# A change to a kernel

A Trainium2 kernel in raw Bass. Each change is traced through the code before it is run; then its result is given, and at the end why.

## The inputs

From the reference program:

~~~python
D_MODEL = 1024
BATCH = 1
SEQ = 256
DEPTH = 1
MEM_LEN = 256
W_A = D_MODEL
A_CONV = 3
W_B = D_MODEL
B_CONV = 31
X_HEADS = 4
X_HEAD_DIM = D_MODEL // X_HEADS
W_X = X_HEADS * X_HEAD_DIM
N_BRANCH = 3
N_IN = 3 * W_A + 2 * W_B + W_X + N_BRANCH * D_MODEL
SPLITS = [W_A, 2 * W_A, 3 * W_A, 3 * W_A + 2 * W_B, 3 * W_A + 2 * W_B + W_X]
N_GROUPS = 4
EXPERTS_PER_GROUP = 8
N_EXPERTS = N_GROUPS * EXPERTS_PER_GROUP
TOP_K_IN_GROUP = 2
D_FF_EXPERT = D_MODEL // 2
EPS = 1e-6
kernel_name = "hybrid_gated_conv_xattn_hmoe"
_drawn_inputs = setup_inputs
def setup_inputs(seed: int = 0) -> dict:
    key = jax.random.key(seed)
    ks = jax.random.split(key, 26)
    f32 = jnp.float32
    nrm = lambda k, shape, scale: jax.random.normal(k, shape, f32) * scale
    L, D = DEPTH, D_MODEL
    return {
        "x": nrm(ks[0], (BATCH, SEQ, D), 1.0),
        "mem": nrm(ks[1], (BATCH, MEM_LEN, D), 1.0),
        "mix_norm_g": 1.0 + nrm(ks[2], (L, D), 0.02),
        "mem_norm_g": 1.0 + nrm(ks[3], (L, D), 0.02),
        "w_in": nrm(ks[4], (L, D, N_IN), D ** -0.5),
        "b_gate": nrm(ks[5], (L, N_BRANCH * D), 0.02),
        "conv_a_w": nrm(ks[6], (L, A_CONV, W_A), A_CONV ** -0.5),
        "w_out_a": nrm(ks[7], (L, W_A, D), W_A ** -0.5),
        "b_glu": nrm(ks[8], (L, 2 * W_B), 0.02),
        "conv_b_w": nrm(ks[9], (L, B_CONV, W_B), B_CONV ** -0.5),
        "conv_b_b": nrm(ks[10], (L, W_B), 0.02),
        "ln_b_g": 1.0 + nrm(ks[11], (L, W_B), 0.02),
        "ln_b_b": nrm(ks[12], (L, W_B), 0.02),
        "w_out_b": nrm(ks[13], (L, W_B, D), W_B ** -0.5),
        "b_out_b": nrm(ks[14], (L, D), 0.02),
        "w_kv": nrm(ks[15], (L, D, 2 * W_X), D ** -0.5),
        "w_out_x": nrm(ks[16], (L, W_X, D), W_X ** -0.5),
        "w_o": nrm(ks[17], (L, D, D), D ** -0.5),
        "ffn_norm_g": 1.0 + nrm(ks[18], (L, D), 0.02),
        "w_group": nrm(ks[19], (L, D, N_GROUPS), D ** -0.5),
        "b_group": nrm(ks[20], (L, N_GROUPS), 0.01),
        "w_router": nrm(ks[21], (L, D, N_EXPERTS), D ** -0.5),
        "b_router": nrm(ks[22], (L, N_EXPERTS), 0.01),
        "w_gate_up": nrm(ks[23], (L, N_EXPERTS, D, 2 * D_FF_EXPERT), D ** -0.5),
        "w_down": nrm(ks[24], (L, N_EXPERTS, D_FF_EXPERT, D), D_FF_EXPERT ** -0.5),
        "final_norm_g": 1.0 + nrm(ks[25], (D,), 0.02),
    }
def setup_inputs(seed=0):
    import zlib
    import numpy as np
    out = dict(_drawn_inputs(seed))
    spreads = {}
    factors = {'mem_norm_g': 8.0,
     'b_gate': 5.542,
     'b_glu': 2.888,
     'conv_b_b': 2.955,
     'ln_b_g': 28.153,
     'ln_b_b': 24.594,
     'b_out_b': 19.254,
     'b_group': 50.04,
     'b_router': 36.1,
     'final_norm_g': 7.851,
     'ffn_norm_g': 6.869}
    for name, (base, spread) in spreads.items():
        noise = np.random.default_rng([zlib.crc32(name.encode()), seed]).standard_normal(out[name].shape)
        drawn = base * np.exp(spread * noise) if base else spread * noise
        out[name] = jnp.asarray(drawn.astype(out[name].dtype))
    for name, factor in factors.items():
        out[name] = (out[name] * factor).astype(out[name].dtype)
    return out
~~~

## The kernel

This version passes the check below. Parts that the changes do not touch are left out, as marked.

~~~python
import concourse.bass as bass
from concourse import mybir
from contextlib import ExitStack
D = 1024
T = 256
P = 128
KT = D // P
TT = T // P
HEADS = 4
HEAD_DIM = D // HEADS
TAPS_A = 3
TAPS_B = 31
GROUPS = 4
EPG = 8
E = GROUPS * EPG
FF = 512
EPS = 1e-6
SLOTS = 64
MAX_ROUNDS = T // SLOTS
PAIRS = E // 2
PER = 4
TURNS = PAIRS // PER
PAIR_UNITS = 6
TURN_UNITS = PER * PAIR_UNITS
# ... lines 25 to 30 stand in the diff
ABOVE = 4.0 * BIG
TAKEN = -4.0 * BIG
TOP = 8
PAD_E = 6
PAD_G = 7
ROUTE_COLS = PAD_E + E + GROUPS + PAD_G
WEIGHT_COLS = 9
PUT_AT = 12
COL = {}
# ... lines 40 to 61 left out
N_UNITS = len(UNITS)
DENSE = 2 * N_UNITS
# ... lines 64 to 71 left out
bf16 = mybir.dt.bfloat16
i32 = mybir.dt.int32
ACT = mybir.ActivationFunctionType
ALU = mybir.AluOpType
AX = mybir.AxisListType
def hybrid_moe_kernel(nc, x, mem, w_dense, w_experts, w_route, cols, rows, consts, out):
    ctx = ExitStack()
    with ctx:
        base = (nc.sbuf_base + 63) // 64 * 64
# ... lines 81 to 87 stand in the diff
        v_sb = at("v_sb", 72 * KB, [TT, D])
        qT = at("qT", 80 * KB, [KT, T])
        probsT = at("probsT", 80 * KB, [HEADS, TT, T])
        mem_sb = at("mem_sb", 88 * KB, [TT, D])
        probs = at("probs", 88 * KB, [HEADS, TT, T])
        A0 = 144 * KB
        inA = at("inA", A0, [2, KT, T], r32)
        z_parts = at("z_parts", A0 + 16 * KB, [3, TT, D], bf16)
        inB = at("inB", A0 + 16 * KB, [2, KT, T], r32)
        ffn_row = at("ffn_row", A0 + 28 * KB, [D])
        xeT = at("xeT", A0, [2, KT, 2, SLOTS])
        B0 = A0 + 32 * KB
        a_mid = at("a_mid", B0, [KT, T])
        merged = at("merged", B0, [KT, T])
        x2 = at("x2", B0, [TT, D])
        gate = at("gate", B0 + 8 * KB, [KT, T])
        zT = at("zT", B0 + 8 * KB, [KT, T])
        conv = at("conv", B0 + 16 * KB, [KT, T])
        x_again = at("x_again", B0 + 16 * KB, [TT, D])
        u_sb = at("u_sb", B0 + 24 * KB, [KT, T])
# ... lines 108 to 113 stand in the diff
        gu_sb = at("gu_sb", B0 + 24 * KB, [2 * FF])
        x3 = at("x3", B0 + 24 * KB, [TT, D])
        S0 = B0 + 32 * KB
        pick2 = at("pick2", S0, [2, TT, 3 * SLOTS], bf16)
        ident_bf = at("ident_bf", S0 + 2 * KB, [P], bf16)
        fold2 = at("fold2", S0 + 2 * KB + 256, [2, SLOTS])
        put_parts = at("put_parts", S0 + 2 * KB + 768, [2, PUT_AT + T], r32)
        put = put_parts[:, :, PUT_AT:PUT_AT + T]
        route = at("route", S0 + 2 * KB + 256, [704])
# ... lines 123 to 125 left out
        ln_mean = at("ln_mean", S0 + 2 * KB, [T])
# ... lines 127 to 140 left out
        stat = at("stat", S6, [24])
        slot_sums = at("slot_sums", S6 + 96, [2, 3])
        loops = at("loops", S6 + 128, [2], i32)
        either_bf = at("either_bf", S6 + 192, [TT, PAIRS], bf16)
        before_bf = at("before_bf", S6 + 256, [P], bf16)
        ones_bf = at("ones_bf", S6 + 512, [P], bf16)
        ps = ctx.enter_context(nc.psum_tensor("ps", [P, 8, 512], f32))
        def c_(name):
            return cst[:, CST[name][0]:CST[name][1]]
        ident, ones, before, fold = c_("ident"), c_("ones"), c_("before"), c_("fold")
        def vec(name, c, k=0):
            a = COL[name] + k * KT + c
            return col[:, a:a + 1]
        def sem(name):
            return ctx.enter_context(nc.semaphore(name))
# ... lines 156 to 162 stand in the diff
        wr_loaded, ffn_loaded, final_loaded, xagain_loaded = map(sem, ("wr_loaded", "ffn_loaded", "final_loaded", "xagain_loaded"))
        fill_ready = sem("fill_ready")
        x_tile_loaded = [sem("x_tile0_loaded"), sem("x_tile1_loaded")]
        sumsq, meansq, root, scaled, xT_turned, x_hi, x_lo = map(sem, ("sumsq", "meansq", "root", "scaled", "xT_turned", "x_hi", "x_lo"))
        memT_turned, mem_hi, mem_lo = map(sem, ("memT_turned", "mem_hi", "mem_lo"))
        glu_value, glu_gate, u_ready = map(sem, ("glu_value", "glu_gate", "u_ready"))
        a_value, a_cv, a_prod, a_hi, a_lo = map(sem, ("a_value", "a_cv", "a_prod", "a_hi", "a_lo"))
        gate_made, merged_a, merged_x, merged_all, merged_hi, merged_lo = map(
            sem, ("gate_made", "merged_a", "merged_x", "merged_all", "merged_hi", "merged_lo"))
        q_made, k_made, v_made = map(sem, ("q_made", "k_made", "v_made"))
        scored, score_max, exps, prob_made, probs_turned, probsT_made, attended, att_hi, att_lo = map(
            sem, ("scored", "score_max", "exps", "prob_made", "probs_turned", "probsT_made", "attended", "att_hi", "att_lo"))
        conv_step, ln_sum, ln_centred, ln_square, ln_sumsq, ln_var, ln_root, ln_scaled, b_silu, b_hi, b_lo = map(
            sem, ("conv_step", "ln_sum", "ln_centred", "ln_square", "ln_sumsq", "ln_var", "ln_root", "ln_scaled", "b_silu", "b_hi", "b_lo"))
        x2_made, z_made, z_part0, z_rest, z_part1, z_part2, zT_turned, zT_made, logits_done = map(
            sem, ("x2_made", "z_made", "z_part0", "z_rest", "z_part1", "z_part2", "zT_turned", "zT_made", "logits_done"))
        route_for_exp, route_exp, member_made, ranked, rank_made = map(
            sem, ("route_for_exp", "route_exp", "member_made", "ranked", "rank_made"))
        pads_set = sem("pads_set")
        loops_made, comb_made = sem("loops_made"), sem("comb_made")
        most_counted = sem("most_counted")
        first_again = sem("first_again")
        unit_used = sem("unit_used")
        pick_made, put_made, gathered, xeT_made = map(sem, ("pick_made", "put_made", "gathered", "xeT_made"))
        gate_out, up_out, slotted, slot_sums_made = map(sem, ("gate_out", "up_out", "slotted", "slot_sums_made"))
        fold2_made, gate_folded, up_folded = map(sem, ("fold2_made", "gate_folded", "up_folded"))
        silu_made, h_made = map(sem, ("silu_made", "h_made"))
        rank_consts, rounds_made, first_gathered, first_xeT_made = map(
            sem, ("rank_consts", "rounds_made", "first_gathered", "first_xeT_made"))
        y_hi_made, y_lo_made, combined = map(sem, ("y_hi_made", "y_lo_made", "combined"))
        sumsq3, out_made, stored = map(sem, ("sumsq3", "out_made", "stored"))
        last_half, last_hi, last_lo, last_down, weighed, last_rstd, out1_made = map(
            sem, ("last_half", "last_hi", "last_lo", "last_down", "weighed", "last_rstd", "out1_made"))
        ident_made, w_o_done, inverses, pool_chain = map(sem, ("ident_made", "w_o_done", "inverses", "pool_chain"))
        dve_chain, warm_ready, warm_used = map(sem, ("dve_chain", "warm_ready", "warm_used"))
        ln_mean_made, ln_rstd_made, conv_summed, squares_summed = map(
            sem, ("ln_mean_made", "ln_rstd_made", "conv_summed", "squares_summed"))
        X2_BANK = (6, 0, 1, 0)
        LOGIT_BANK = (7, 6)
        Y = [ps[:, b, :] for b in range(4)]
        G0, G1 = ps[:, 4, :], ps[:, 5, :]
        DN = [ps[:, 6, :], ps[:, 7, :]]
        def sums(t):
# ... lines 206 to 225 stand in the diff
                        ("e_left", PAD_E + E), ("g_off", GROUPS), ("p_g", 0), ("w1", 0),
                        ("g_exp", GROUPS), ("below", E), ("diff", 0), ("member", E), ("weights", E),
                        ("columns", 3 * PAIRS)):
            size = TT * max(n, 1)
            if name == "below":
                to_exp = route[:, route_at:route_at + TT * (E + 1)]
            R[name] = route[:, route_at:route_at + size]
            if n:
                R[name] = R[name].rearrange("p (t e) -> p t e", e=n)
            route_at += size
        def wide(a, n):
            return a.rearrange("p (t o) -> p t o", o=1).to_broadcast([P, TT, n])
        def gathered_view():
            return ps[:, 6:8, :].rearrange("p a (c x s) -> p (a c) x s", x=2, s=SLOTS)
        FIRST_GATHER = ((0, 2, 4), (2, 4, 6), (4, 8, 7))
        def first_gathered_view(piece):
            c0, c1, bank = FIRST_GATHER[piece]
# ... lines 243 to 245 left out
        def _(sp):
            for t in range(TT):
                sp.dma_start(x_sb[:, t, :], x[t * P:(t + 1) * P, :]).then_inc(x_tile_loaded[t], 16)
            sp.dma_start(cst[:, :], consts).then_inc(cst_loaded, 16)
            sp.dma_start(col[:, :], cols).then_inc(col_loaded, 16)
            for u in range(N_UNITS):
                slot = raw_slot(u)[0]
                if u >= RAW_DENSE:
                    sp.wait_ge(lo_made, 2 * (u - RAW_DENSE) + 2)
                src, dst = w_dense[u], raw[:, slot, :]
                if u == 0:
                    sp.dma_start(dst[:, 0:HALF // 2], src[:, 0:HALF // 2]).then_inc(first_quarter_loaded, 16)
                    sp.dma_start(dst[:, HALF // 2:HALF], src[:, HALF // 2:HALF]).then_inc(second_quarter_loaded, 16)
                    sp.dma_start(dst[:, HALF:UNIT], src[:, HALF:UNIT]).then_inc(raw_loaded[slot], 16)
                elif u == 1:
                    sp.dma_start(dst[:, 0:HALF], src[:, 0:HALF]).then_inc(third_half_loaded, 16)
                    sp.dma_start(dst[:, HALF:UNIT], src[:, HALF:UNIT]).then_inc(raw_loaded[slot], 16)
                else:
                    sp.dma_start(dst, src).then_inc(raw_loaded[slot], 16)
                if u == 1:
# ... lines 266 to 291 stand in the diff
            last_turn = nc.sync.value_load(loops[0:1, 0:1], min_val=TURNS - 1, max_val=MAX_ROUNDS * TURNS - 1)
# ... lines 293 to 304 stand in the diff
                             x3[:, t, g * 512:(g + 1) * 512]).then_inc(stored, 16)
            sp.wait_ge(stored, 16 * 2 * TT)
        @block.gpsimd
        def _(pool):
            for i in range(4):
                pool.wait_ge(glu_value, i + 1)
                pool.wait_ge(glu_gate, i + 1)
                nc.gpsimd.tensor_tensor(u_sb[:, 2 * i:2 * i + 2, :], u_sb[:, 2 * i:2 * i + 2, :],
                                        gate[:, 2 * i:2 * i + 2, :], ALU.mult).then_inc(u_ready, 1)
# ... lines 314 to 341 left out
            pool.wait_ge(most_counted, 1)
# ... lines 343 to 347 left out
            nc.gpsimd.tensor_scalar(loops[:, 0:1], more_turns, float(TURNS - 1), None, ALU.add).then_inc(loops_made, 1)
# ... lines 349 to 357 left out
        def _(act):
            def make_hi(N, slot, loaded, h):
                if N == 2:
                    act.wait_ge(third_half_loaded, 16)
                else:
                    act.wait_ge(raw_loaded[slot], loaded)
                if N >= CONV:
                    act.wait_ge(half_used, N - (CONV - 1))
                return nc.scalar.activation(conv_half(hi, N), raw_half(slot, h), ACT.Copy)
            def dense_hi(N):
                slot, before_ = raw_slot(N // 2)
                make_hi(N, slot, 16 * (before_ + 1), N % 2).then_inc(hi_made, 1)
            act.wait_ge(warm_ready, 1)
            nc.scalar.activation(stat[:, 23:24], stat[:, 23:24], ACT.Sqrt).then_inc(warm_used, 1)
            for t in range(TT):
                act.wait_ge(x_tile_loaded[t], 16)
                nc.scalar.activation(conv[:, 4 * t:4 * t + 4, :].rearrange("p a b -> p (a b)"), x_sb[:, t, :],
                                     ACT.Square, accum_out=stat[:, t:t + 1]).then_inc(sumsq, 1)
                act.wait_ge(meansq, t + 1)
                nc.scalar.activation(stat[:, 6 + t:7 + t], stat[:, 4 + t:5 + t], ACT.Sqrt).then_inc(root, 1)
# ... lines 378 to 385 left out
            def mem_squares():
                act.wait_ge(mem_loaded, 16)
                act.wait_ge(sumsq, 2)
                for t in range(TT):
                    nc.scalar.activation(conv[:, 4 * t:4 * t + 4, :].rearrange("p a b -> p (a b)"), mem_sb[:, t, :],
                                         ACT.Square, accum_out=stat[:, 2 + t:3 + t]).then_inc(sumsq, 1)
                act.wait_ge(meansq, 3)
                nc.scalar.activation(stat[:, 10:12], stat[:, 8:10], ACT.Sqrt).then_inc(root, 1)
# ... lines 394 to 398 left out
            def softmax_exp(h):
                for t in range(TT):
                    act.wait_ge(score_max, h + 1)
                    nc.scalar.activation(probs[:, h, t, :], ps[:, 6 + h % 2, t * T:(t + 1) * T], ACT.Exp,
                                         bias=stat[:, 12 + t + 2 * (h % 2):13 + t + 2 * (h % 2)],
                                         scale=HEAD_DIM ** -0.5,
                                         accum_out=stat[:, 16 + t + 2 * (h % 2):17 + t + 2 * (h % 2)]).then_inc(exps, 1)
# ... lines 406 to 427 left out
            def branch_b_hi():
                act.wait_ge(b_silu, KT)
                act.dma_start(x_again[:, :, :], x.rearrange("(t p) d -> p t d", p=P)).then_inc(xagain_loaded, 16)
                act.wait_ge(half_used, FIRST["out_x"] + 4)
                nc.scalar.activation(inB[:, 0, :, :], u_sb[:, :, :], ACT.Copy).then_inc(b_hi, 1)
            def expert_xeT(i, par):
                act.wait_ge(gathered, i)
                nc.scalar.activation(xeT[:, par, :, :, :], gathered_view(), ACT.Copy).then_inc(xeT_made, 1)
            def x2_square(g, t):
                act.wait_ge(x2_made, 2 * g + t + 1)
                act.wait_ge(sumsq, 4 + 2 * g + t)
                nc.scalar.activation(square_out[:, :], x2[:, t, 512 * g:512 * g + 512], ACT.Square,
                                     accum_out=stat[:, 2 * t + g:2 * t + g + 1]).then_inc(sumsq, 1)
# ... lines 441 to 453 left out
            def warm_root():
                act.wait_ge(warm_used, 1)
                nc.scalar.activation(stat[:, 23:24], stat[:, 23:24], ACT.Sqrt).then_inc(warm_used, 1)
# ... lines 457 to 459 left out
            def load_ffn_row():
                act.wait_ge(half_used, FIRST["w_o"])
                act.dma_start(ffn_row[:, :], rows[0:1, :].to_broadcast([P, D])).then_inc(ffn_loaded, 16)
# ... lines 463 to 476 left out
            for n in range(DENSE):
# ... lines 478 to 482 left out
                if name in ("glu_value", "glu_gate", "gate0", "gate1", "gate2", "a_value", "q", "k"):
                    act.wait_ge(half_used, n + 1)
# ... lines 485 to 514 left out
                elif name == "v" and n % 2 == 1:
                    act.wait_ge(half_used, n + 1)
# ... lines 517 to 538 left out
            nc.scalar.activation(stat[:, 6:8], stat[:, 4:6], ACT.Sqrt).then_inc(root, 1)
# ... lines 540 to 548 left out
            nc.scalar.activation(stat[:, 23:24], stat[:, 23:24], ACT.Silu).then_inc(warm_used, 1)
            for piece, (c0, c1, _) in enumerate(FIRST_GATHER):
                act.wait_ge(first_gathered, piece + 1)
                nc.scalar.activation(xeT[:, 0, c0:c1, :, :], first_gathered_view(piece), ACT.Copy).then_inc(first_xeT_made, 1)
# ... lines 553 to 556 left out
            def y_out(used):
                act.wait_ge(unit_used, used)
# ... lines 559 to 564 left out
            def step(j, r, turn_before=None):
                first = isinstance(j, int)
                last_pair = turn_before is not None and r == PER - 1
                start = first and r == 0
                i, par = PER * j + r, r % 2
# ... lines 570 to 576 left out
                act.wait_ge(unit_used, used(1))
                if not start:
                    act.wait_ge(gate_folded, i)
                nc.scalar.activation(gu_sb[:, 0:FF], G0, ACT.Copy).then_inc(gate_out, 1)
                if start:
                    first_slots_again(0, 0)
                    act.wait_ge(comb_made, 1)
                    act.wait_ge(most_counted, 1)
# ... lines 585 to 588 left out
                nc.scalar.activation(put_parts[:, par, :], G0[:, 0:PUT_AT + T], ACT.Copy).then_inc(put_made, 1)
                slot_folds(i, par)
                act.wait_ge(unit_used, used(3))
                if not start:
                    act.wait_ge(up_folded, i)
                nc.scalar.activation(gu_sb[:, FF:2 * FF], G1, ACT.Copy, scale=slot_sums[:, par, 0:1]).then_inc(up_out, 1)
                act.wait_ge(gate_folded, i + 1)
                nc.scalar.activation(h_sb[:, par, :, :, :].rearrange("p f x s -> p (f x s)"), G0, ACT.Silu).then_inc(silu_made, 1)
# ... lines 597 to 599 left out
            last_turn = nc.scalar.value_load(loops[0:1, 0:1], min_val=TURNS - 1, max_val=MAX_ROUNDS * TURNS - 1)
# ... lines 601 to 607 left out
            for g in range(2):
                act.wait_ge(last_down, g + 1)
                nc.scalar.activation(last_y[:, 0, g * 512:(g + 1) * 512], (G0, G1)[g], ACT.Copy).then_inc(last_hi, 1)
            act.wait_ge(warm_used, 3)
            nc.scalar.activation(stat[:, 23:24], stat[:, 23:24], ACT.Sqrt).then_inc(warm_used, 1)
            act.wait_ge(warm_used, 4)
            def square(t, g):
                act.wait_ge(combined, (TT * PER) * last_turn + (TT * (PER - 1) + 2 * t + g + 1))
                a = t * D + g * 512
                nc.scalar.activation(gate[:, a // T:a // T + 2, :].rearrange("p a b -> p (a b)"), Y[2 * t + g],
                                     ACT.Square, accum_out=stat[:, 2 * t + g:2 * t + g + 1]).then_inc(sumsq3, 1)
            def last_root(t):
                act.wait_ge(meansq, 5 + t)
                nc.scalar.activation(stat[:, 6 + t:7 + t], stat[:, 4 + t:5 + t], ACT.Sqrt).then_inc(root, 1)
            def scaled_first_half(t):
                act.wait_ge(last_rstd, t + 1)
                act.wait_ge(weighed, 2 * t + 1)
# ... lines 625 to 637 left out
        def _(dve):
# ... lines 639 to 659 left out
            for t in range(TT):
                dve.wait_ge(sumsq, t + 1)
                roots[0] += 1
                nc.vector.tensor_scalar(stat[:, 4 + t:5 + t], stat[:, t:t + 1], 1.0 / D, EPS,
                                        ALU.mult, ALU.add).then_inc(meansq, 1)
                dve.wait_ge(root, roots[0])
                link(nc.vector.reciprocal(stat[:, 20 + t:21 + t], stat[:, 6 + t:7 + t]))
                nc.vector.tensor_scalar(x_sb[:, t, :], x_sb[:, t, :], stat[:, 20 + t:21 + t], None,
                                        ALU.mult).then_inc(scaled, 1)
# ... lines 669 to 683 left out
            def mem_scale():
# ... lines 685 to 687 left out
                for t in range(TT):
                    nc.vector.tensor_scalar(mem_sb[:, t, :], mem_sb[:, t, :], stat[:, 22 + t:23 + t], None,
                                            ALU.mult).then_inc(scaled, 1)
# ... lines 691 to 696 left out
            def softmax_max(h):
# ... lines 698 to 703 left out
                nc.vector.tensor_scalar(m, m, HEAD_DIM ** -0.5, None, ALU.mult).then_inc(score_max, 1)
            def softmax_norm(h):
# ... lines 706 to 708 left out
                for t in range(TT):
                    nc.vector.tensor_scalar(probs[:, h, t, :], probs[:, h, t, :], stat[:, s + t:s + t + 1], None,
                                            ALU.mult).then_inc(prob_made, 1)
# ... lines 712 to 718 left out
            def conv_taps(count):
                for s in range(conv_done[0], min(conv_done[0] + count, TAPS_B * KT)):
# ... lines 721 to 726 left out
                    else:
                        dve.wait_ge(conv_step, s - KT + 1)
                        nc.vector.scalar_tensor_tensor(conv[:, c, shift:T], u_sb[:, c, 0:T - shift], w,
                                                       conv[:, c, shift:T], ALU.mult, ALU.add).then_inc(conv_step, 1)
# ... lines 731 to 742 left out
            def ln_centre():
                dve.wait_ge(ln_sum, 1)
                nc.vector.tensor_scalar(ln_mean[:, :], ps[:, 6, 0:T], 1.0 / D, None, ALU.mult).then_inc(ln_mean_made, 1)
# ... lines 746 to 749 left out
            def ln_variance():
                dve.wait_ge(ln_sumsq, 1)
                nc.vector.tensor_scalar(ln_rstd[:, :], ps[:, 7, 0:T], 1.0 / D, EPS, ALU.mult, ALU.add).then_inc(ln_var, 1)
            def ln_scale():
# ... lines 754 to 757 left out
                for h in range(2):
                    nc.vector.tensor_tensor(conv[:, 4 * h:4 * h + 4, :], conv[:, 4 * h:4 * h + 4, :],
                                            all_channels(ln_mean[:, :]), ALU.mult).then_inc(ln_scaled, 1)
# ... lines 761 to 764 left out
            def z_scaled(g, t):
                dve.wait_ge(ffn_loaded, 16)
                dve.wait_ge(x2_made, 2 * g + t + 1)
                half_row = slice(g * 512, (g + 1) * 512)
                nc.vector.tensor_tensor(z_sb[:, t, half_row], x2[:, t, half_row], ffn_row[:, half_row], ALU.mult).then_inc(z_made, 1)
            def z_remainder(g, t):
                dve.wait_ge(z_made, 2 * g + t + 1)
                dve.wait_ge(z_part0, 2 * g + t + 1)
                half_row = slice(g * 512, (g + 1) * 512)
                nc.vector.tensor_tensor(z_sb[:, t, half_row], z_sb[:, t, half_row], z_parts[:, 0, t, half_row],
                                        ALU.subtract).then_inc(z_rest, 1)
            def z_third(g, t):
                dve.wait_ge(z_rest, 2 * g + t + 1)
                dve.wait_ge(z_part1, 2 * g + t + 1)
                half_row = slice(g * 512, (g + 1) * 512)
# ... lines 780 to 796 left out
            for n in range(DENSE):
# ... lines 798 to 802 left out
                if name in ("a_c", "a_b", "out_a", "out_x", "out_b"):
                    dve.wait_ge(half_used, n + 1)
                if name == "a_c":
                    dve.wait_ge(a_value, q4 + 1)
                    nc.vector.tensor_tensor(a_mid[:, two, :], bank2, a_mid[:, two, :], ALU.mult).then_inc(bank_free[b], 1)
                    dve.wait_ge(bank_free[b], n // RING + 1)
                    dve.wait_ge(u_ready, 4)
                    for c in (2 * q4, 2 * q4 + 1):
                        nc.vector.tensor_scalar(gate[:, c, :], a_mid[:, c, :], vec("conv_a", c, TAPS_A - 1), None,
                                                ALU.mult).then_inc(a_cv, 1)
                    for shift in range(1, TAPS_A):
                        for c in (2 * q4, 2 * q4 + 1):
                            dve.wait_ge(a_cv, 2 * TAPS_A * q4 + 2 * (shift - 1) + c % 2 + 1)
                            nc.vector.scalar_tensor_tensor(gate[:, c, shift:T], a_mid[:, c, 0:T - shift],
                                                           vec("conv_a", c, TAPS_A - 1 - shift),
                                                           gate[:, c, shift:T], ALU.mult, ALU.add).then_inc(a_cv, 1)
                elif name == "a_b":
                    dve.wait_ge(a_cv, 2 * TAPS_A * (q4 + 1))
                    nc.vector.tensor_tensor(gate[:, two, :], bank2, gate[:, two, :], ALU.mult).then_inc(a_prod, 1)
                    dve.wait_ge(a_prod, q4 + 1)
                    dve.sem_inc(bank_free[b], 1)
                elif name == "out_a":
                    dve.wait_ge(gate_made, q4 + 1)
                    nc.vector.tensor_tensor(merged[:, two, :], bank2, gate[:, two, :], ALU.mult).then_inc(merged_a, 1)
# ... lines 827 to 842 left out
                elif name == "w_o" and n % 2 == 1:
# ... lines 844 to 846 left out
                    for t in range(TT):
                        if t == 0:
                            dve.wait_ge(w_o_done, g + 1)
                        else:
# ... lines 851 to 855 left out
                            dve.wait_ge(half_used, n + 1)
                        nc.vector.tensor_tensor(x2[:, t, 512 * g:512 * g + 512], ps[:, (n - 1 + t) % RING, :],
                                                x_again[:, t, 512 * g:512 * g + 512], ALU.add).then_inc(x2_made, 1)
# ... lines 859 to 885 left out
            nc.vector.tensor_scalar(stat[:, 4:6], stat[:, 8:10], 1.0 / D, EPS, ALU.mult, ALU.add).then_inc(meansq, 1)
# ... lines 887 to 901 left out
            dve.wait_ge(logits_done, 1)
# ... lines 903 to 920 left out
            nc.vector.tensor_tensor(either_bf[:, :, :], member[:, :, 0:PAIRS], member[:, :, PAIRS:E], ALU.add).then_inc(member_made, 1)
# ... lines 922 to 946 left out
            nc.vector.tensor_reduce(stat[:, 12:13], ps[:, 5, 2 * PAIRS:3 * PAIRS], AX.X, ALU.max).then_inc(most_counted, 1)
# ... lines 948 to 952 left out
            def y_out_lo(count):
                dve.wait_ge(y_hi_made, count)
# ... lines 955 to 957 left out
            def step(j, r, turn_before=None):
                first = isinstance(j, int)
                i, par = PER * j + r, r % 2
# ... lines 961 to 969 left out
                nc.vector.tensor_tensor(h_sb[:, par, :, :, :], h_sb[:, par, :, :, :], up, ALU.mult).then_inc(h_made, 1)
# ... lines 971 to 974 left out
            last_turn = nc.vector.value_load(loops[0:1, 0:1], min_val=TURNS - 1, max_val=MAX_ROUNDS * TURNS - 1)
            turn_before = nc.vector.value_load(loops[0:1, 1:2], min_val=TURNS - 2, max_val=MAX_ROUNDS * TURNS - 2)
            with dve.Fori(1, last_turn) as j:
                for r in range(PER):
                    step(j, r)
            for r in range(PER):
                step(last_turn, r, turn_before)
            y_out_lo(PER * last_turn + (PER - 1))
            for g in range(2):
                dve.wait_ge(last_hi, g + 1)
                half_row = slice(g * 512, (g + 1) * 512)
                nc.vector.tensor_tensor(last_y[:, 1, half_row], (G0, G1)[g], last_y[:, 0, half_row].bitcast(f32),
                                        ALU.subtract).then_inc(last_lo, 1)
            dve.wait_ge(final_loaded, 16)
# ... lines 989 to 995 stand in the diff
                nc.vector.tensor_scalar(stat[:, 4 + t:5 + t], stat[:, 8 + t:9 + t], 1.0 / D, EPS, ALU.mult, ALU.add).then_inc(meansq, 1)
            def last_inverse(t):
                dve.wait_ge(root, 5 + t)
                nc.vector.reciprocal(stat[:, 20 + t:21 + t], stat[:, 6 + t:7 + t]).then_inc(last_rstd, 1)
                dve.wait_ge(last_rstd, t + 1)
            weigh(0, 0)
            mean_square(0)
            weigh(0, 1)
            last_inverse(0)
            weigh(1, 0)
            mean_square(1)
# ... lines 1007 to 1013 stand in the diff
            mm = nc.tensor.matmul
            def fill(count):
                for _ in range(count):
                    mm(ps[:, 3, :], fill_bf[:, 0:P], fill_bf[:, :], start=True, stop=True)
            pe.wait_ge(fill_ready, 1)
            fill(16)
            pe.wait_ge(cst_loaded, 16)
            def turn(dst_bank, src, done):
# ... lines 1022 to 1024 left out
                last.then_inc(done, 1)
# ... lines 1026 to 1033 left out
            def x2_turn(c2):
                pe.wait_ge(x2_made, 2 * (c2 // 2) + 2)
# ... lines 1036 to 1038 left out
            def first_columns(N):
# ... lines 1040 to 1066 left out
                last.then_inc(half_used, 1)
            def columns(N, acts):
# ... lines 1069 to 1075 left out
                last.then_inc(half_used, 1)
            def contraction(N, acts, tile_done=None):
# ... lines 1078 to 1090 left out
                last.then_inc(half_used, 1)
# ... lines 1092 to 1139 left out
            def channel_sum(bank, tile_sum, ready, done):
                pe.wait_ge(ready, 1)
                mm(ps[:, bank, 0:T], ones, tile_sum, start=True, stop=True).then_inc(done, 1)
            def logits(c0, c1):
# ... lines 1144 to 1152 left out
                if c1 == KT:
                    last.then_inc(logits_done, 1)
# ... lines 1155 to 1203 left out
            mm(ps[:, 5, 2 * PAIRS:3 * PAIRS], ones_bf[:, :], either_bf[:, 1, :], start=False, stop=True).then_inc(ranked, 1)
            def first_gather(piece):
                c0, c1, bank = FIRST_GATHER[piece]
                for part_ in range(3):
                    pe.wait_ge((z_part0, z_part1, z_part2)[part_], TT if c1 <= 4 else 2 * TT)
                    for t in range(TT):
                        for c in range(c0, c1):
                            last = mm(ps[:, bank, (c - c0) * 2 * SLOTS:(c - c0 + 1) * 2 * SLOTS],
                                      z_parts[:, part_, t, c * P:(c + 1) * P], pick2[:, 0, t, 0:2 * SLOTS],
                                      start=(part_ == 0 and t == 0 and c == c0), stop=(part_ == 2 and t == TT - 1),
                                      skip_group_check=True)
                last.then_inc(first_gathered, 1)
            def gather(i, par, tiles=range(KT)):
                pe.wait_ge(pick_made, i + 1)
                for c in tiles:
                    dst = ps[:, 6 + c // 4, c % 4 * 2 * SLOTS:(c % 4 + 1) * 2 * SLOTS]
                    for k in range(3 * TT):
                        part_, t = k // TT, k % TT
                        last = mm(dst, z_parts[:, part_, t, c * P:(c + 1) * P],
                                  pick2[:, par, t, 0:2 * SLOTS],
                                  start=(k == 0 and c % 4 == 0), stop=(k == 3 * TT - 1), skip_group_check=True)
# ... lines 1225 to 1249 stand in the diff
                            last.then_inc(done, 1)
                if not done:
                    last.then_inc(unit_used, 1)
            def combine(par, tiles=range(TT)):
                for t in tiles:
                    for g in range(2):
                        for y in (y_hi[:, g * 512:(g + 1) * 512], y_lo[g][:, :]):
                            last = mm(Y[2 * t + g], put[:, par, t * P:(t + 1) * P], y,
                                      start=False, stop=False, skip_group_check=True)
                    last.then_inc(combined, 1)
            pe.wait_ge(pick_made, 1)
            for piece in range(3):
                first_gather(piece)
            def step(j, r, at_pair, turn_before=None):
                first = isinstance(j, int)
                last_pair = turn_before is not None and r == PER - 1
                i, par = PER * j + r, r % 2
                start = first and r == 0
                def gate_up(q, pieces=()):
                    gate_or_up(j, unit_of(r, q, start), q, par, pieces)
                if not start:
# ... lines 1271 to 1291 stand in the diff
                    return pick2[:, par, t, x * SLOTS:(x + 2) * SLOTS]
                for t in range(TT):
                    if start and t == 0:
                        pe.wait_ge(comb_made, 1)
                        pe.wait_ge(ident_made, 1)
                    for x in range(2):
                        mm(G0[:, 0:WEIGHT_COLS], picked(t, x), comb[:, t, at_pair, :].rearrange("p o k -> p (o k)"),
                           start=(t == 0 and x == 0), stop=(t == TT - 1 and x == 1), skip_group_check=True)
                for t in range(TT):
                    for x in range(2):
# ... lines 1302 to 1307 stand in the diff
                for f in range(FF // P):
                    for c in (0, SLOTS):
                        last = mm(G0[c:c + SLOTS, f * 2 * SLOTS:(f + 1) * 2 * SLOTS], gu_sb[:, f * P + c:f * P + c + SLOTS],
                                  fold2[:, :, :].rearrange("p x s -> p (x s)"), start=True, stop=True, skip_group_check=True,
                                  tile_position=(0, c))
                last.then_inc(gate_folded, 1)
                def fold_up():
                    pe.wait_ge(up_out, i + 1)
                    for f in range(FF // P):
                        for c in (0, SLOTS):
                            last = mm(G1[c:c + SLOTS, f * SLOTS:(f + 1) * SLOTS],
                                      gu_sb[:, FF + f * P + c:FF + f * P + c + SLOTS], fold,
# ... lines 1320 to 1330 left out
            for r in range(PER):
                step(0, r, slice(r, r + 1))
            pe.wait_ge(loops_made, 1)
            last_turn = nc.tensor.value_load(loops[0:1, 0:1], min_val=TURNS - 1, max_val=MAX_ROUNDS * TURNS - 1)
            turn_before = nc.tensor.value_load(loops[0:1, 1:2], min_val=TURNS - 2, max_val=MAX_ROUNDS * TURNS - 2)
            with pe.Fori(1, last_turn) as j:
                for r in range(PER):
                    step(j, r, bass.ds(j % TURNS * PER + r, 1))
            for r in range(PER):
                step(last_turn, r, slice(PAIRS - PER + r, PAIRS - PER + r + 1), turn_before)
            pe.wait_ge(h_made, PER * last_turn + PER)
            down(last_turn, unit_of(PER, 0, False), 0, 1, (G0, G1), last_half)
# ... lines 1343 to 1349 stand in the diff
                    pe.wait_ge(last_lo, g + 1)
                    for part_ in range(2):
                        last = mm(Y[2 * t + g], put[:, 1, t * P:(t + 1) * P], last_y[:, part_, g * 512:(g + 1) * 512],
                                  start=False, stop=False, skip_group_check=True)
                    last.then_inc(combined, 1)
def kernel(x, mem, mix_norm_g, mem_norm_g, w_in, b_gate, conv_a_w, w_out_a, b_glu,
           conv_b_w, conv_b_b, ln_b_g, ln_b_b, w_out_b, b_out_b, w_kv, w_out_x, w_o,
           ffn_norm_g, w_group, b_group, w_router, b_router, w_gate_up, w_down, final_norm_g):
# ... lines 1358 to 1377 left out
    gate_up = np.asarray(w_gate_up[0]).reshape(2, PAIRS, KT, P, 2, FF).transpose(1, 4, 0, 3, 2, 5).reshape(PAIRS, 4, P, UNIT)
    down = np.asarray(w_down[0]).reshape(2, PAIRS, FF // P, P, D).transpose(1, 0, 3, 2, 4).reshape(PAIRS, 2, P, UNIT)
    w_experts = np.concatenate([gate_up, down], axis=1)
# ... lines 1381 to 1398 left out
~~~

## The check

Each version is built for the chip and then run in the instruction-level simulator with its race detector on. The run must end, and the outputs must be finite and agree with the reference within bounds. A version can fail by a data race, a semaphore race, a deadlock, NaN or inf, wrong values, a read of memory that it has not written, or a refusal by the build. The simulator fills memory that was never written with NaN and refuses most reads of bytes that still belong to an earlier tile.

## Change 1, to the kernel above

~~~diff
--- before.py
+++ after.py
@@ -25,6 +25,7 @@
 HALF = 2048
 UNIT = 2 * HALF
 RAW = 8
+ONCE = 2
 RAW_DENSE = 4
 CONV = 3
 BIG = 1.0e30
@@ -81,7 +82,7 @@
         def at(name, offset, shape, dt=f32):
             return nc.alloc_sbuf_tensor_at(name, [P] + shape, dt, offset=base + offset)
         KB = 1024
-        raw = at("raw", 0, [RAW, UNIT])
+        raw = at("raw", 0, [RAW + 1, UNIT])
         hi = at("hi", 96 * KB, [CONV, HALF], r32)
         lo = at("lo", 120 * KB, [CONV, HALF], r32)
         kT = at("kT", 64 * KB, [KT, T])
@@ -108,6 +109,7 @@
         x_sb = at("x_sb", B0 + 24 * KB, [TT, D])
         z_sb = at("z_sb", B0 + 24 * KB, [TT, D])
         h_sb = at("h_sb", B0, [2, 4, 2, SLOTS])
+        raw_y = at("raw_y", B0 + 8 * KB, [UNIT])
         y_hi = at("y_hi", B0 + 4 * KB, [D], r32)
         y_lo = [at("y_lo0", A0 + 28 * KB, [FF], r32), at("y_lo1", B0 + 30 * KB, [FF], r32)]
         last_y = at("last_y", A0 + 8 * KB, [2, D], r32)
@@ -156,7 +158,7 @@
         first_quarter_loaded, second_quarter_loaded, third_half_loaded = map(
             sem, ("first_quarter_loaded", "second_quarter_loaded", "third_half_loaded"))
         first_quarter_lo = sem("first_quarter_lo")
-        raw_loaded = [sem(f"raw_loaded{s}") for s in range(RAW)]
+        raw_loaded = [sem(f"raw_loaded{s}") for s in range(RAW + ONCE)]
         hi_made, lo_made, half_used = sem("hi_made"), sem("lo_made"), sem("half_used")
         bank_free = [sem(f"bank_free{b}") for b in range(RING)]
         mem_loaded, cst_loaded, col_loaded = map(sem, ("mem_loaded", "cst_loaded", "col_loaded"))
@@ -206,20 +208,32 @@
             return ps[:, 2 * t:2 * t + 2, :].rearrange("p a b -> p (a b)")
         def raw_slot(u):
             return (u + 2) % RAW_DENSE, u // RAW_DENSE
-        RAW_BASE = [0] * RAW
+        RAW_BASE = [0] * (RAW + ONCE)
         for u in range(N_UNITS):
             RAW_BASE[raw_slot(u)[0]] += 1
-        def expert_slot(m):
-            return (4, 5, 0, 1, 2, 3, 6, 7)[m % RAW]
+        RING_ORDER = (4, 5, 0, 1, 2, 3, 6, 7)
+        def expert_slot(j, m):
+            if isinstance(j, int) and m < RAW:
+                return RING_ORDER[m]
+            if isinstance(j, int) and m < RAW + ONCE:
+                return m
+            return RING_ORDER[(m - ONCE) % RAW]
+        def expert_raw(j, m):
+            slot = expert_slot(j, m)
+            return raw_y[:, :] if slot == RAW + 1 else raw[:, slot, :]
         def landed(j, m):
-            slot = expert_slot(m)
-            return raw_loaded[slot], 16 * TURN_UNITS // RAW * j + 16 * (RAW_BASE[slot] + 1 + m // RAW)
+            slot = expert_slot(j, m)
+            before_ = m - RAW - ONCE
+            uses = 1 if isinstance(j, int) and before_ < 0 else 2 + before_ // RAW
+            return raw_loaded[slot], 16 * TURN_UNITS // RAW * j + 16 * (RAW_BASE[slot] + uses)
+        LAST_PIECES = ((0, 2, 0, 2), (2, 4, 0, 1), (2, 4, 1, 2))
         def unit_of(r, q, start):
             return q if start else PAIR_UNITS * r + q - 2
         def raw_half(slot, h):
             return raw[:, slot, h * HALF:(h + 1) * HALF].rearrange("p (a b) -> p a b", b=T)
         def conv_half(buf, N):
             return buf[:, N % CONV, :].rearrange("p (a b) -> p a b", b=T)
+        final_row = expert_raw(None, unit_of(PER - 1, 0, False))[:, 0:D]
         NL = GROUPS + E
         R, route_at = {}, 0
         for name, n in (("logit", ROUTE_COLS), ("g_top", TOP), ("e_top", TOP), ("g_left", GROUPS + PAD_G),
@@ -266,26 +280,30 @@
                     sp.dma_start(mem_sb[:, :, :], mem.rearrange("(t p) d -> p t d", p=P)).then_inc(mem_loaded, 16)
                     sp.dma_start(route_w[:, :], w_route).then_inc(wr_loaded, 16)
             experts = w_experts.rearrange("(j u) m p n -> u m p j n", u=PER)
-            def load(m, pair, j, q):
-                slot = expert_slot(m)
-                sp.dma_start(raw[:, slot, :].rearrange("p (a n) -> p a n", a=1), experts[pair, q, :, bass.ds(j, 1), :])\
-                    .then_inc(raw_loaded[slot], 16)
+            def load(j, m, pair, at_turn, q):
+                sp.dma_start(expert_raw(j, m).rearrange("p (a n) -> p a n", a=1), experts[pair, q, :, bass.ds(at_turn, 1), :])\
+                    .then_inc(raw_loaded[expert_slot(j, m)], 16)
             sp.wait_ge(attended, HEADS)
             for m in range(TURN_UNITS - 2):
                 if 2 <= m < PAIR_UNITS:
                     sp.wait_ge(lo_made, DENSE - 2 * PAIR_UNITS + 2 * m + 2)
-                elif PAIR_UNITS <= m < RAW:
-                    sp.wait_ge(half_used, DENSE - 1 + m - PAIR_UNITS)
-                elif m >= RAW:
-                    sp.wait_ge(unit_used, m - RAW + 1)
+                elif m == RAW - 2:
+                    sp.wait_ge(half_used, DENSE - 1)
+                elif m == RAW - 1:
+                    sp.wait_ge(half_used, DENSE)
+                elif m == RAW + 1:
+                    sp.wait_ge(x2_made, 4)
+                    sp.wait_ge(logits_done, 1)
+                elif m >= RAW + ONCE:
+                    sp.wait_ge(unit_used, m + 1 - (RAW if m >= 2 * RAW + ONCE else RAW + ONCE))
                 r, q = ((0, m) if m < 4 else ((m + 2) // PAIR_UNITS, (m + 2) % PAIR_UNITS))
-                load(m, r if q < 4 else r - 1, 0, q)
+                load(0, m, r if q < 4 else r - 1, 0, q)
             def turn_loads(j, j_mod, j_before):
                 for r in range(PER):
                     for q in range(PAIR_UNITS):
                         m = unit_of(r, q, False)
                         sp.wait_ge(unit_used, TURN_UNITS * j + (m - RAW + 1))
-                        load(m, r if q < 4 else (r + PER - 1) % PER, j_mod if q < 4 or r else j_before, q)
+                        load(j, m, r if q < 4 else (r + PER - 1) % PER, j_mod if q < 4 or r else j_before, q)
             with sp.Fori(1, TURNS) as j:
                 turn_loads(j, j, j - 1)
             sp.wait_ge(loops_made, 1)
@@ -293,12 +311,18 @@
             with sp.If(last_turn > TURNS - 1):
                 with sp.Fori(TURNS, last_turn + 1) as j:
                     turn_loads(j, j % TURNS, (j + (TURNS - 1)) % TURNS)
-            for q in (4, 5):
-                m = unit_of(PER, q - 4, False)
-                sp.wait_ge(unit_used, TURN_UNITS * last_turn + (m - RAW + 1))
-                load(m, PER - 1, TURNS - 1, q)
-            sp.wait_ge(unit_used, TURN_UNITS * last_turn + (TURN_UNITS - 5))
-            sp.dma_start(raw[:, 0, 0:D], rows[1:2, :].to_broadcast([P, D])).then_inc(final_loaded, 16)
+            m = unit_of(PER, 0, False)
+            sp.wait_ge(unit_used, TURN_UNITS * last_turn + (m - RAW + 1))
+            load(last_turn, m, PER - 1, TURNS - 1, 4)
+            m = unit_of(PER, 1, False)
+            sp.wait_ge(unit_used, TURN_UNITS * last_turn + (m - RAW + 1))
+            for c0, c1, g0, g1 in LAST_PIECES:
+                sp.dma_start(expert_raw(last_turn, m).rearrange("p (f d) -> p f d", d=D)[:, c0:c1, g0 * 512:g1 * 512],
+                             w_experts[PAIRS - 1, 5].rearrange("p (f d) -> p f d", d=D)[:, c0:c1, g0 * 512:g1 * 512])\
+                    .then_inc(raw_loaded[expert_slot(last_turn, m)], 16)
+            m = unit_of(PER - 1, 0, False)
+            sp.wait_ge(unit_used, TURN_UNITS * last_turn + (m + 1))
+            sp.dma_start(final_row, rows[1:2, :].to_broadcast([P, D])).then_inc(final_loaded, 16)
             for t, g, made, count in ((0, 0, out1_made, 1), (0, 1, out_made, 1), (1, 1, out_made, 2)):
                 sp.wait_ge(made, count)
                 sp.dma_start(out[t * P:(t + 1) * P, g * 512:(g + 1) * 512],
@@ -989,7 +1013,7 @@
             def weigh(t, g):
                 half_row = slice(g * 512, (g + 1) * 512)
                 dve.wait_ge(sumsq3, 2 * t + g + 1)
-                nc.vector.tensor_tensor(x3[:, t, half_row], Y[2 * t + g], raw[:, 0, half_row], ALU.mult).then_inc(weighed, 1)
+                nc.vector.tensor_tensor(x3[:, t, half_row], Y[2 * t + g], final_row[:, half_row], ALU.mult).then_inc(weighed, 1)
             def mean_square(t):
                 dve.wait_ge(sumsq3, 2 * t + 2)
                 link(nc.vector.tensor_reduce(stat[:, 8 + t:9 + t], stat[:, 2 * t:2 * t + 2], AX.X, ALU.add))
@@ -1007,7 +1031,7 @@
             dve.wait_ge(weighed, 2)
             nc.vector.tensor_scalar(x3[:, 0, 512:D], x3[:, 0, 512:D], stat[:, 20:21], None, ALU.mult).then_inc(out_made, 1)
             last_inverse(1)
-            nc.vector.scalar_tensor_tensor(x3[:, 1, 512:D], Y[3], stat[:, 21:22], raw[:, 0, 512:D], ALU.mult,
+            nc.vector.scalar_tensor_tensor(x3[:, 1, 512:D], Y[3], stat[:, 21:22], final_row[:, 512:D], ALU.mult,
                                            ALU.mult).then_inc(out_made, 1)
         @block.tensor
         def _(pe):
@@ -1225,25 +1249,28 @@
                 if c == KT - 1:
                     last.then_inc(gathered, 1)
             def gate_or_up(j, m, q, par, pieces=()):
-                slot, x = expert_slot(m), q % 2
+                w, x = expert_raw(j, m), q % 2
                 pe.wait_ge(*landed(j, m))
                 for k in range(KT):
                     if pieces:
                         pe.wait_ge(first_xeT_made, pieces[k])
                     c = k % 2 * SLOTS
-                    last = mm((G0, G1)[q // 2][c:c + SLOTS, :], xeT[:, par, k, x, :], raw[:, slot, k * FF:(k + 1) * FF],
+                    last = mm((G0, G1)[q // 2][c:c + SLOTS, :], xeT[:, par, k, x, :], w[:, k * FF:(k + 1) * FF],
                               start=(x == 0 and k < 2), stop=(x == 1 and k >= KT - 2), skip_group_check=True,
                               tile_position=(0, c))
                 last.then_inc(unit_used, 1)
-            def down(j, m, x, par, banks=DN, done=None):
-                slot = expert_slot(m)
-                pe.wait_ge(*landed(j, m))
+            def down(j, m, x, par, banks=DN, done=None, pieces=False):
+                w = expert_raw(j, m)
+                loaded, count = landed(j, m)
+                pe.wait_ge(loaded, count)
                 for f2 in range(2):
                     for g in range(2):
+                        if pieces and f2 == 1:
+                            pe.wait_ge(loaded, count + 16 * (g + 1))
                         for f in (2 * f2, 2 * f2 + 1):
                             c = f % 2 * SLOTS
                             a = f * D + g * 512
-                            last = mm(banks[g][c:c + SLOTS, :], h_sb[:, par, f, x, :], raw[:, slot, a:a + 512],
+                            last = mm(banks[g][c:c + SLOTS, :], h_sb[:, par, f, x, :], w[:, a:a + 512],
                                       start=(x == 0 and f2 == 0), stop=(x == 1 and f2 == 1), skip_group_check=True,
                                       tile_position=(0, c))
                         if done and f2 == 1:
@@ -1271,21 +1298,14 @@
                     pe.wait_ge(xeT_made, i)
                     pe.wait_ge(silu_made, i)
                 gate_up(0, (1, 1, 2, 2, 3, 3, 3, 3) if start else ())
+                gate_up(1)
                 if not first or r >= 2:
                     pair_before = PER * turn_before + (PER - 1) if r == 0 and turn_before is not None else PER * j + (r - 1)
                     pe.wait_ge(put_made, pair_before)
                     pe.wait_ge(y_lo_made, 2 * pair_before)
                     combine(par)
-                gate_up(1)
                 if not last_pair:
-                    gather(i + 1, (r + 1) % 2, (0, 1, 2, 3))
-                if not start:
-                    pe.wait_ge(h_made, i)
-                else:
-                    pe.wait_ge(most_counted, 1)
-                gate_up(2)
-                if not last_pair:
-                    gather(i + 1, (r + 1) % 2, (4, 5, 6, 7))
+                    gather(i + 1, (r + 1) % 2)
                 pe.wait_ge(gate_out, i + 1)
                 pe.wait_ge(first_again, i + 1)
                 def picked(t, x):
@@ -1302,6 +1322,11 @@
                         last = mm(G0[:, PUT_AT + t * P:PUT_AT + (t + 1) * P], picked(t, x), ident_bf[:, :],
                                   start=(x == 0), stop=(x == 1), skip_group_check=True)
                 last.then_inc(slotted, 1)
+                if not start:
+                    pe.wait_ge(h_made, i)
+                else:
+                    pe.wait_ge(most_counted, 1)
+                gate_up(2)
                 gate_up(3)
                 pe.wait_ge(fold2_made, i + 1)
                 pe.wait_ge(put_made, i + 1)
@@ -1343,7 +1368,7 @@
             pe.wait_ge(put_made, PER * last_turn + (PER - 1))
             pe.wait_ge(y_lo_made, 2 * PER * last_turn + 2 * (PER - 1))
             combine(0)
-            down(last_turn, unit_of(PER, 1, False), 1, 1, (G0, G1), last_down)
+            down(last_turn, unit_of(PER, 1, False), 1, 1, (G0, G1), last_down, True)
             pe.wait_ge(put_made, PER * last_turn + PER)
             for t in range(TT):
                 for g in range(2):
~~~

### Trace

1. The hunks, in order.
- `ONCE = 2` is new.
- `raw` grows to 9 slots of 16 KiB; slot 8 is bytes 128 to 144 KiB.
- `raw_y` is new at B0+8 KiB, 16 KiB long.
- `raw_loaded` grows to 10 semaphores.
- `expert_slot`, `expert_raw` and `landed` take `j`; `LAST_PIECES` and `final_row` are new.
- SP: `load` and the turn-0 waits change.
- SP: the last unit is loaded as three DMAs on one semaphore; the final row moves.
- DVE: two reads move to `final_row`.
- PE: `gate_or_up` and `down` use `expert_raw`; `down` gains `pieces` waits.
- PE `step`: `gate_up(1)` moves ahead of `combine`, `gather` becomes one call, `gate_up(2)` moves behind `slotted`.
- The last `down` passes `pieces=True`.

2. Space. With `UNIT = 4096` fp32, nine slots end at 144 KiB, which is A0. `raw_y` covers B0+8 to B0+24 KiB, the bytes of `gate`/`zT` and `conv`/`x_again`; `y_hi` ends at B0+8 and `gu_sb` starts at B0+24. Nothing grows past an existing tensor.

3. Slots. Turn 0: m=0..7 take 4,5,0,1,2,3,6,7; m=8 takes slot 8; m=9 takes `raw_y`; m=10..17 take `RING_ORDER[0..7]`; m=18..21 take 4,5,0,1. Turn j≥1 starts at m=`unit_of(0,0,False)`=-2, index (-4)%8=4, slot 2. The ring continues without a jump, since 24 is a multiple of 8.

4. Counts in `landed`, in units of 16 above `RAW_BASE`, with 3 uses per slot per turn. Turn 0: m<10 gives 1, m=10..17 gives 2, m=18..21 gives 3. Slots 4,5,0,1 thus have 3 loads, slots 2,3,6,7 have 2. Turn 1, m=-2: `before_`=-12, uses 2+(-2)=0, total 3, the third load of slot 2. m=2: index 0, slot 4, `before_`=-8, uses 1, total 4. m=10: total 5; m=18: total 6. Last turn, m=22: index 4, slot 2, `before_`=12, uses 3, total 3j+3; m=-2, 6, 14 gave 3j, 3j+1, 3j+2. m=23 is slot 3, likewise 3j+3. All counts agree with the loads.

5. Does a load overwrite a slot still in use? m=10 reuses the slot of m=0 and waits `unit_used >= 10+1-10 = 1`. m=17 waits 8, the unit m=7. m=18 reuses m=10 and waits 18+1-8=11. Turn 1, m=-2 waits 24+(-2-8+1)=15, unit 14 of turn 0, whose index (14-2)%8=4 is slot 2. `unit_used` still rises in order q=0,1,2,3 after the reorder, so these close.

6. Slot 8 overlaps `lo` (120 to 144 KiB). m=8 has no wait of its own, but SP has passed `sp.wait_ge(half_used, DENSE)` at m=7, the last dense use. That line closes it.

7. `raw_y` load, m=9. It waits `x2_made >= 4`, after the last DVE read of `x_again`, and `logits_done >= 1`, the end of `logits`; the `zT` reads inside it are left out. `square_out` and `comb` are allocated in left-out lines, so no overlap can be shown. Later, `square` writes `gate` only after `combined`, long past the PE read of unit 9.

8. `final_row`. `unit_of(3,0,False)`=16, index 14%8=6, slot 6. The DMA waits `unit_used >= 24*last_turn+17`. Turn 0 makes 22 increments, so unit m of turn j makes number 24j+m+1 (j=1, m=-2 gives 23); 24j+17 is unit 16 itself. The next loads, m=22 and 23, go to slots 2 and 3. DVE reads after `dve.wait_ge(final_loaded, 16)`, so writer and reader are ordered.

9. PE reorder. `gate_up(2)` keeps its `h_made`/`most_counted` wait in front. The G0 matmuls now precede it and still follow `gate_out >= i+1`. ACT signals `gate_out` after `used(1)`, which PE has issued by then, so that pair has no cycle. With `start`, PE waits `first_again`, `comb_made`, `ident_made`; ACT's `first_slots_again(0, 0)` comes after `gate_out` and its body is left out. The whole `gather` into banks 6 and 7 now comes earlier for tiles 4..7; the bank 6 half stood at this point before. Readers of `DN` (`y_out`, `y_out_lo`) and the opening waits of `step` are partly left out, so bank 7 is not decided by the printed lines.

10. Last unit, addresses. The view is [P, 4, 1024]. Piece 0 is f 0..1, all columns; piece 1 is f 2..3, columns 0..511; piece 2 is f 2..3, columns 512..1023. Together they cover 4096 elements once. The source `w_experts[15, 5]` equals `experts[3, 5, :, 3]`, as pair 15 = 3·4+3. Runs are contiguous 2 or 8 KiB and the operands are legal for an SP DMA.

11. Last unit, semaphore. Let C = `count` for m=23. Before the three DMAs, `raw_loaded[3]` stands at C-16, because SP waited `unit_used >= 24j+16`, unit 15, which PE read after that slot's previous load landed. SP then issues three `dma_start` calls back to back, each `.then_inc(raw_loaded[3], 16)`, with no wait between them. PE waits C before f=0,1, then C+16 before f2=1, g=0, then C+32 before f2=1, g=1.

12. Does C mean that piece 0 has landed? The Trainium skill, DMA: Bandwidth & Descriptors, says a DMA's 16 arrives as separate +1 writes from engines that finish independently, and that completion is not FIFO per issuing engine. It warns that two DMAs in flight on one semaphore let the later one's early completions fill the count the earlier one is waited for. Here C can be made of 16 increments drawn from any of the three pieces, and piece 0 is twice the size of the others. C+16 can likewise be made of increments drawn from all three pieces, leaving part of piece 1 unlanded under `w[:, a:a + 512]` for f=2,3, g=0. Only C+32 is unambiguous. No printed line orders the three increments, and this code runs on every input.

13. Contrast with the split loads of u=0 and u=1: each part there has its own semaphore (`first_quarter_loaded`, `second_quarter_loaded`, `third_half_loaded`). The new pieces have none. No deadlock follows, since all 48 increments arrive.

14. Weighing. Slots, counts, space and `final_row` close. The earlier places, the `raw_y` load and the bank 7 gather, show no fault in printed lines, though parts are left out. The waits at C and C+16 can be met by different increments, which is structural and does not depend on data. The PE read of slot 3 against an unlanded piece is a data race that follows from it, but the wait `pe.wait_ge(loaded, count)` and the unordered increments are met first. The forecast is a semaphore race on `raw_loaded[3]`.

Verdict before the run: it fails with a semaphore race (chance of passing: 12 in 100).

### Result

The version failed with a semaphore race.

~~~text
SemaphoreRace: PE (I-7225) waits for semaphore $107 raw_loaded3 >= 320, which can be met by SP (I-648) (incremented it to 320) and also by SP (I-650) (incremented it to 352): on hardware the wait may pass after either.
~~~

## Trying a fix

Step 12 found it: 320 is C, the wait of PE (I-7225); SP (I-648) reaches 320 and SP (I-650) reaches 352 on `raw_loaded3`. Each piece needs its own semaphore. `raw_loaded[8]` and `raw_loaded[9]`, idle since turn 0, supply two, which also cures C+16.

~~~diff
--- before.py
+++ after.py
@@ -317,8 +317,8 @@
             m = unit_of(PER, 1, False)
             sp.wait_ge(unit_used, TURN_UNITS * last_turn + (m - RAW + 1))
-            for c0, c1, g0, g1 in LAST_PIECES:
+            for piece, (c0, c1, g0, g1) in enumerate(LAST_PIECES):
                 sp.dma_start(expert_raw(last_turn, m).rearrange("p (f d) -> p f d", d=D)[:, c0:c1, g0 * 512:g1 * 512],
                              w_experts[PAIRS - 1, 5].rearrange("p (f d) -> p f d", d=D)[:, c0:c1, g0 * 512:g1 * 512])\
-                    .then_inc(raw_loaded[expert_slot(last_turn, m)], 16)
+                    .then_inc(raw_loaded[(expert_slot(last_turn, m), RAW, RAW + 1)[piece]], 16)
             m = unit_of(PER - 1, 0, False)
             sp.wait_ge(unit_used, TURN_UNITS * last_turn + (m + 1))
@@ -1267,5 +1267,5 @@
                     for g in range(2):
                         if pieces and f2 == 1:
-                            pe.wait_ge(loaded, count + 16 * (g + 1))
+                            pe.wait_ge(raw_loaded[RAW + g], 32)
                         for f in (2 * f2, 2 * f2 + 1):
                             c = f % 2 * SLOTS
~~~

Semaphores 8 and 9 have base 0 and one load each in turn 0, so each stands at 16 and its piece takes it to 32. PE's early waits for 16 precede the pieces through `unit_used`. Slot 3 now gets only piece 0, which meets C. No semaphore or space is added. The main risk is a fault hidden so far, in the `raw_y` bytes or the earlier bank 7 gather, where lines are left out. Chance of passing: 84 in 100.

The patched version passed the check.

The run confirms that 16 increments per piece, on three semaphores, remove the ambiguity; the patched version was not run on a chip. The patch cures the fault: PE still starts on the first piece while the others may be in flight, and no wait or DMA was taken away. It gives up nothing of the change. Three new semaphores would serve as well and would leave `raw_loaded[RAW]` and `raw_loaded[RAW + 1]` to turn 0.

## Why change 1 failed

The rule comes from the Trainium skill, DMA: Bandwidth & Descriptors: the 16 arrives as separate engine completions, and DMAs in flight on one semaphore can fill each other's count. A chip can be harmed: that page reports stale reads on trn2 from this pattern, here stale weights in the last `down`.

In the earlier kernel that wait followed one whole-unit `load`, the only DMA in flight on the slot's semaphore.

The trace in hindsight. Steps 11 and 12 decided it and hold.

Steps 6, 7 and 9 rested in part on left-out lines: which dense half `half_used >= DENSE` covers, the reads inside `logits`, the placement of `square_out` and `comb`, `first_slots_again` and the readers of `DN`. The patched version keeps slot 8, the `raw_y` load, `final_row` and the PE reorder unchanged, so the simulator finds no fault there. The data race that step 14 named as a consequence goes with the repair.

To carry over. When one load is split into several DMAs so that a reader can start on the first piece, check that each piece has its own semaphore. With a shared one and no wait between issues, no count of it below the full total shows that any given piece has landed.
